# A change to a kernel

A Trainium2 kernel in Tile for eight cores. Each change is traced through the code before it is run; then its result is given, and at the end why.

## The inputs

From the reference program:

~~~python
D_MODEL = 2048
BATCH = 1
SEQ = 512
DEPTH = 1
N_HEADS_A = 8
HEAD_DIM_A = 128
D_A = N_HEADS_A * HEAD_DIM_A
MOBA_BLOCK = 256
MOBA_TOPK = 3
Q_CHUNK = 32
N_BUCKETS = 32
MAX_DISTANCE = 128
N_HEADS_B = 8
QK_DIM_B = 128
V_DIM_B = 128
D_B_QK = N_HEADS_B * QK_DIM_B
D_B = N_HEADS_B * V_DIM_B
RET_CHUNK = 128
ROT_BASE = 10000.0
D_PLE = 256
EPS = 1e-6
SPLIT_SIZES = (D_A, D_A, D_A, D_A, D_B_QK, D_B_QK, D_B, D_B, D_MODEL, D_MODEL)
D_IN = sum(SPLIT_SIZES)
kernel_name = 'hybrid_moba_retention_gated_block'
_drawn_inputs = setup_float32
def setup_float32(seed: int = 0) -> dict:
    key = jax.random.key(0)
    ks = jax.random.split(key, 13)
    f32 = jnp.float32
    nrm = lambda k, shape, s: jax.random.normal(k, shape, f32) * s
    return {
        'x': nrm(ks[0], (BATCH, SEQ, D_MODEL), 1.0),
        'p': nrm(ks[1], (DEPTH, BATCH, SEQ, D_PLE), 1.0),
        'g_mix': 1.0 + nrm(ks[2], (DEPTH, D_MODEL), 0.02),
        'w_in': nrm(ks[3], (DEPTH, D_MODEL, D_IN), D_MODEL ** -0.5),
        'w_a': nrm(ks[4], (DEPTH, D_A, D_MODEL), D_A ** -0.5),
        'w_b': nrm(ks[5], (DEPTH, D_B, D_MODEL), D_B ** -0.5),
        'w_out': nrm(ks[6], (DEPTH, D_MODEL, D_MODEL), D_MODEL ** -0.5),
        'g_ple': 1.0 + nrm(ks[7], (DEPTH, D_MODEL), 0.02),
        'w_ple_gate': nrm(ks[8], (DEPTH, D_MODEL, D_MODEL), D_MODEL ** -0.5),
        'w_ple_proj': nrm(ks[9], (DEPTH, D_PLE, D_MODEL), D_PLE ** -0.5),
        'rel_bias': nrm(ks[10], (N_BUCKETS, N_HEADS_A), 0.5),
        'g_final': 1.0 + nrm(ks[11], (D_MODEL,), 0.02),
    }
def setup_float32(seed=0):
    import zlib
    import numpy as np
    out = dict(_drawn_inputs(seed))
    spreads = {}
    factors = {'g_mix': 4.705, 'g_ple': 8.0, 'rel_bias': 3.112, 'g_final': 2.905}
    for name, (base, spread) in spreads.items():
        noise = np.random.default_rng([zlib.crc32(name.encode()), seed]).standard_normal(out[name].shape)
        drawn = base * np.exp(spread * noise) if base else spread * noise
        out[name] = __import__('jax').numpy.asarray(drawn.astype(out[name].dtype))
    for name, factor in factors.items():
        out[name] = (out[name] * factor).astype(out[name].dtype)
    return out
def setup_inputs():
    return {k: jnp.asarray(v).astype(jnp.bfloat16) for k, v in setup_float32(0).items()}
~~~

## The kernel

This version passes the check below. Parts that the changes do not touch are left out, as marked.

~~~python
import math
import ml_dtypes
import numpy as np
from concourse import bass, mybir
BF = mybir.dt.bfloat16
F32 = mybir.dt.float32
AF = mybir.ActivationFunctionType
ALU = mybir.AluOpType
AX = mybir.AxisListType
EIGHT = ("core_a", "core_b", "hbm")
S = 512
D = 2048
H = 8
EPS = 1e-6
MASKED = -3.0e38
def input_shard_spec():
    return {
        "x": (None, None, EIGHT),
        "g_mix": (None, EIGHT),
# ... lines 20 to 24 left out
        "rel_bias": (None, EIGHT),
        "g_ple": (None, EIGHT),
        "g_final": (EIGHT,),
    }
def _t5_bucket(n):
    nf = np.maximum(n, 1).astype(np.float32)
    large = 16 + (np.log(nf / np.float32(16)) / np.float32(math.log(8.0)) * np.float32(16)).astype(np.int32)
    return np.where(n < 16, n, np.minimum(large, 31))
def _tables():
    bf = ml_dtypes.bfloat16
    ident = np.eye(128, dtype=np.float32)
    perm = np.zeros((128, 128), np.float32)
    for i in range(64):
        perm[2 * i + 1, 2 * i] = -1.0
        perm[2 * i, 2 * i + 1] = 1.0
    theta = (1.0 / (10000.0 ** np.linspace(0.0, 1.0, 64, dtype=np.float32))).astype(np.float32)
    ang = (np.arange(S, dtype=np.float32)[:, None] * theta[None, :]).astype(np.float64)
    cos = np.repeat(np.cos(ang).T, 2, axis=0)
    sin = np.repeat(np.sin(ang).T, 2, axis=0)
    lg = np.log(1.0 - 2.0 ** (-5.0 - np.arange(H)))
    diff = np.arange(S)[None, :] - np.arange(128)[:, None]
    dec = np.where(diff >= 0, np.exp(np.maximum(diff, 0)[None] * lg[:, None, None]), 0.0) * 128 ** -0.5
    dist = 511 - np.arange(640)
    hot = np.zeros((32, 640), np.float32)
    for u in range(512):
        hot[_t5_bucket(np.array(dist[u]))[()], u] = 1.0
    neg = np.where(dist >= 0, 0.0, MASKED).astype(np.float32)[None, :]
    return dict(
        ident=ident.astype(bf),
        flip=ident[::-1].copy().astype(bf),
        perm=perm.astype(bf),
        cos=cos.astype(bf),
        sin=sin.astype(bf),
        dec=dec.astype(bf),
        hot=hot.astype(bf),
        neg=neg.astype(bf),
    )
def kernel(tc, ins, outs):
    nc = tc.nc
    tab = {k: nc.inline_tensor(v, name="tab_" + k) for k, v in _tables().items()}
    with (
        tc.tile_pool(name="sb", bufs=1) as sb,
        tc.tile_pool(name="wk", bufs=2) as wk,
        tc.tile_pool(name="ps", bufs=1, space=bass.MemoryType.PSUM) as ps,
# ... lines 69 to 81 stand in the diff
        _Body(tc, ins, outs[0], tab, sb, wk, ps, sh).run()
class _Body:
    def __init__(self, tc, ins, out, tab, sb, wk, ps, sh):
        self.tc, self.ins, self.out, self.tab = tc, ins, out, tab
        self.sb, self.wk, self.ps, self.sh = sb, wk, ps, sh
    def run(self):
        tc, nc, ins, out, tab = self.tc, self.tc.nc, self.ins, self.out, self.tab
        sb, wk, ps, sh = self.sb, self.wk, self.ps, self.sh
        V, A, G, T = nc.vector, nc.scalar, nc.gpsimd, nc.tensor
        w_in = ins["w_in"]
        HALF = [slice(0, 256), slice(256, 512)]
        def mm_tile(name):
            return ps.tile([128, 512], F32, name=name, tag="mm", bufs=5)
        def tp_tile(name):
            return ps.tile([128, 1024], BF, name=name, tag="tp", bufs=2)
        def o_tile(name):
            return ps.tile([128, 512], F32, name=name, tag="o", bufs=1)
        def f512(name, n=512):
            return wk.tile([128, n], F32, name=name, tag="f512", bufs=4)
# ... lines 101 to 115 stand in the diff
            src = w_in[0, :, bass.ds(pid * 256 + 8192, 256)].rearrange("(r j p) c -> j p r c", j=2, p=128)
            eng.dma_start(out=w_ga[j][:], in_=src[j])
        def load_w(name, col, width):
            t = sb.tile([128, 16, width], BF, name=name, tag=name)
            nc.sync.dma_start(
                out=t[:], in_=w_in[0, :, bass.ds(pid * width + col, width)].rearrange("(k p) c -> p k c", p=128)
            )
            return t
        def load_c(name, tag, src):
            t = sb.tile([128, 8, 256], BF, name=name, tag=tag)
            nc.sync.dma_start(out=t[:], in_=src.rearrange("(k p) c -> p k c", p=128))
            return t
        load_ga(0, nc.sync)
        hot = sb.tile([32, 640], BF, name="hot")
        nc.sync.dma_start(out=hot[:], in_=tab["hot"][:, :])
        relb = sb.tile([32, 1], BF, name="relb")
        nc.sync.dma_start(out=relb[:], in_=ins["rel_bias"][:, :])
        neg = sb.tile([1, 640], BF, name="neg")
        nc.sync.dma_start(out=neg[:], in_=tab["neg"][:, :])
        flip = sb.tile([128, 128], BF, name="flip")
        nc.sync.dma_start(out=flip[:], in_=tab["flip"][:, :])
        perm = sb.tile([128, 128], BF, name="perm")
        nc.sync.dma_start(out=perm[:], in_=tab["perm"][:, :])
        gplr = sb.tile([2, 128], BF, name="gplr")
        nc.sync.dma_start(out=gplr[:], in_=ins["g_ple"][0, :].rearrange("(k p) -> k p", p=128))
        load_ga(1, nc.sync)
        warm = sb.tile([128, 256], BF, name="warm")
        G.memset(warm[:], 0.0)
        ones_b = sb.tile([128, 128], BF, name="ones_b")
        G.memset(ones_b[:], 1.0)
        wact = sb.tile([128, 4], F32, name="wact")
# ... lines 147 to 161 stand in the diff
            def parted(pattern):
                sem = free.pop(0)
                sent = []
                def send(dst, src):
                    sent.append((dst, cc.remote_dma_broadcast_einops(dst, src, remote_sem=sem, repeat=pattern)))
                def wait():
                    cc.wait_inc(sem, sum(n for _, n in sent), acquire=[d for d, _ in sent])
                return send, wait
            def gather(dst, src, pattern="R p c -> S p R c"):
                send, wait = parted(pattern)
                send(dst, src)
                wait()
            p_warm = o_tile("p_warm")
            def warm_up(n):
                for _ in range(n):
# ... lines 177 to 188 stand in the diff
                pts.append(pt)
                for j in range(2):
                    for t in range(2):
                        T.transpose(
                            pt[:, j * 256 + t * 128 : j * 256 + t * 128 + 128],
# ... lines 194 to 212 stand in the diff
            p_b2 = mm_tile("p_b2")
            T.matmul(p_b2[0:1, 0:128], relb[:], hot[:, 512:640], start=True, stop=True)
            bvec = sb.tile([1, 640], BF, name="bvec")
            V.tensor_tensor(bvec[:, 0:512], p_b[0:1, :], neg[:, 0:512], ALU.add)
            V.tensor_tensor(bvec[:, 512:640], p_b2[0:1, 0:128], neg[:, 512:640], ALU.add)
            bflip = sb.tile([128, 512], BF, name="bflip")
# ... lines 219 to 227 stand in the diff
            sin = sb.tile([128, S], BF, name="sin")
            nc.sync.dma_start(out=sin[:], in_=tab["sin"][:, :])
            w_kb = load_w("w_kb", 5120, 128)
            w_zb = load_w("w_zb", 7168, 128)
            w_v = sb.tile([128, 16, 2, 128], BF, name="w_v", tag="w_v")
            for j, col in enumerate((2048, 6144)):
                nc.sync.dma_start(
                    out=w_v[:, :, j, :],
                    in_=w_in[0, :, bass.ds(pid * 128 + col, 128)].rearrange("(k p) c -> p k c", p=128),
                )
            dec = sb.tile([128, S], BF, name="dec")
            nc.sync.dma_start(out=dec[:], in_=tab["dec"][bass.ds(pid, 1), :, :].rearrange("o p c -> (o p) c"))
            p_sb = sb.tile([128, 4, 256], BF, name="p_sb")
            nc.sync.dma_start(out=p_sb[:], in_=ins["p"][0, 0, :, :].rearrange("(t p) c -> p t c", p=128))
            wp = sb.tile([128, 2, 256], BF, name="wp")
            nc.sync.dma_start(out=wp[:], in_=ins["w_ple_proj"][0, :, :].rearrange("(k p) c -> p k c", p=128))
            gfin = sb.tile([128, 256], BF, name="gfin")
            nc.sync.dma_start(out=gfin[:], in_=ins["g_final"][None, :].to_broadcast([128, 256]))
            w_za = load_w("w_za", 3072, 128)
            w_gb = load_w("w_gb", 10240, 256)
            p_ga = [[mm_tile("p_ga00"), mm_tile("p_ga01")], [mm_tile("p_ga10"), mm_tile("p_ga11")]]
            def ga_mm(i, h):
                for r in range(8):
                    for j in range(2):
# ... lines 252 to 258 stand in the diff
            ga_mm(0, 0)
# ... lines 260 to 273 stand in the diff
            p_R = o_tile("p_R")
            for i in range(2):
                T.matmul(
                    p_R[:], ones_b[:], diag[:, i].rearrange("p t c -> p (t c)"), start=(i == 0), stop=(i == 1)
                )
            R = sb.tile([128, S], F32, name="R")
            V.tensor_copy(R[:], p_R[:])
            Rq = sb.tile([128, S], F32, name="Rq")
            A.mul(Rq[:], R[:], 128 ** -0.5)
            t_g = [sb.tile([128, 2, S], BF, name=f"t_g{i}") for i in range(2)]
            def sig(dst, p, r):
                g = f512("gtmp", r.shape[-1])
                V.tensor_tensor(g[:], p, r, ALU.mult)
                A.activation(dst, g[:], AF.Tanh, scale=0.5)
            ga_mm(1, 1)
            for h in range(2):
                for j in range(2):
                    sig(t_g[0][:, j, HALF[h]], p_ga[h][j][:, 0:256], R[:, HALF[h]])
            def proj(w, name, lo=0):
                p = mm_tile(name)
                for k in range(16):
                    T.matmul(p[:], w[:, k, lo : lo + 128], xT(k), start=(k == 0), stop=(k == 15))
                return p
            def split(p, scale, name):
                f = f512(name + "_f")
                V.tensor_tensor(f[:], p[:], scale[:], ALU.mult)
                hi = sb.tile([128, S], BF, name=name + "_hi")
                A.copy(hi[:], f[:])
                lo = sb.tile([128, S], BF, name=name + "_lo")
                V.tensor_tensor(lo[:], f[:], hi[:], ALU.subtract)
                return hi, lo
            qa_hi, qa_lo = split(proj(w_qa, "p_qa"), Rq, "qa")
            ka_hi, ka_lo = split(proj(w_ka, "p_ka"), R, "ka")
            p_qb = proj(w_qb, "p_qb")
            qb = sb.tile([128, S], BF, name="qb", tag="qb")
            V.tensor_tensor(qb[:], p_qb[:], R[:], ALU.mult)
            p_bias = o_tile("p_bias")
            T.matmul(p_bias[:], flip[:], bflip[:], start=True, stop=True)
            bias = sb.tile([128, 512], F32, name="bias", tag="x_sb")
            A.copy(bias[:], p_bias[:])
            pe, sm = [None] * 4, [None] * 4
            def soft_in(t):
                n = 128 * (t + 1)
                p = mm_tile(f"p_s{t}")
                qs = slice(t * 128, t * 128 + 128)
                T.matmul(p[:, 0:n], qa_hi[:, qs], ka_hi[:, 0:n], start=True, stop=False)
                T.matmul(p[:, 0:n], qa_hi[:, qs], ka_lo[:, 0:n], start=False, stop=False)
                T.matmul(p[:, 0:n], qa_lo[:, qs], ka_hi[:, 0:n], start=False, stop=True)
                s = f512("s_sb")
                V.tensor_tensor(s[:, 0:n], p[:, 0:n], bias[:, 384 - 128 * t : 512], ALU.add)
                nmx = sb.tile([128, 1], F32, name=f"nmx{t}")
                V.tensor_reduce(nmx[:], s[:, 0:n], AX.X, ALU.max, negate=True)
                pe[t] = b512(f"pe{t}", [128, 512])
                sm[t] = sb.tile([128, 1], F32, name=f"sm{t}")
                A.activation(pe[t][:, 0:n], s[:, 0:n], AF.Exp, bias=nmx[:], accum_out=sm[t][:])
            pn = [sb.tile([128, 512], BF, name=f"pn{t}", tag=f"pn{t}") for t in range(4)]
            pT_a = [sb.tile([128, 4, 128], BF, name=f"pT_a{t}") for t in range(4)]
            def soft_out(t):
                n = 128 * (t + 1)
                rs = sb.tile([128, 1], F32, name=f"rs{t}")
                V.reciprocal(rs[:], sm[t][:])
                V.tensor_scalar(pn[t][:, 0:n], pe[t][:, 0:n], rs[:], None, ALU.mult)
            def trans_a(t):
                pt = tp_tile(f"ptp{t}")
                for j in range(t + 1):
                    T.transpose(pt[:, j * 128 : j * 128 + 128], pn[t][:, j * 128 : j * 128 + 128], ident[:])
                A.copy(pT_a[t][:, 0 : t + 1, :].rearrange("p j c -> p (j c)"), pt[:, 0 : 128 * (t + 1)])
            def rotate(q, name):
                t1 = b512("rt1", [128, S])
                V.tensor_tensor(t1[:], q[:], cos[:], ALU.mult)
                pp = o_tile("pp_" + name)
                T.matmul(pp[:], perm[:], q[:], start=True, stop=True)
                t2 = b512("rt2", [128, S])
                V.tensor_tensor(t2[:], pp[:], sin[:], ALU.mult)
                r = sb.tile([128, S], BF, name=name)
                V.tensor_tensor(r[:], t1[:], t2[:], ALU.add)
                return r
            soft_in(0)
            soft_in(1)
            p_kb = proj(w_kb, "p_kb")
            soft_out(0)
            soft_out(1)
            qbT = rotate(qb, "qbT")
            soft_in(2)
            soft_in(3)
            trans_a(0)
            trans_a(1)
            kb = sb.tile([128, S], BF, name="kb", tag="kb")
            V.tensor_tensor(kb[:], p_kb[:], R[:], ALU.mult)
            wa = load_c("wa", "w_ga0", ins["w_a"][0, :, :])
            wb = load_c("wb", "w_ga1", ins["w_b"][0, :, :])
            w_o = [
                load_c(f"w_o{i}", t, ins["w_out"][0, 1024 * i : 1024 * i + 1024, :])
                for i, t in enumerate(("w_qa", "w_ka"))
            ]
            p_zb = proj(w_zb, "p_zb")
            soft_out(2)
            soft_out(3)
# ... lines 372 to 386 stand in the diff
            def proj_v(t):
                p = mm_tile(f"p_v{t}")
# ... lines 389 to 395 stand in the diff
                    )
                A.activation(v_sb[t][:].rearrange("p j c -> p (j c)"), p[:, 0:256], AF.Copy, scale=r1[:, t : t + 1])
            pT_b = [sb.tile([128, 512], BF, name=f"pT_b{j}", tag=f"pT_b{j}") for j in range(4)]
            def scores_b(j):
                n = 512 - 128 * j
                p = mm_tile(f"p_sb{j}")
# ... lines 402 to 415 stand in the diff
                    T.transpose(
                        ptp[:, k * 512 + t * 128 : k * 512 + t * 128 + 128],
                        p_sb[:, t, k * 128 : k * 128 + 128],
                        ident[:],
                    )
            A.copy(pT[:].rearrange("p k c -> p (k c)"), ptp[:])
            gpl = sb.tile([128, 2], F32, name="gpl")
            ptg = tp_tile("ptg")
            T.transpose(ptg[:, 0:2], gplr[:], ident[0:2, 0:2])
            V.tensor_scalar(gpl[:], ptg[:, 0:2], 0.5 * D ** 0.5, None, ALU.mult)
            proj_v(3)
            w_g = sb.tile([128, 16, 256], BF, name="w_g", tag="w_v")
            nc.sync.dma_start(out=w_g[:], in_=ins["w_ple_gate"][0, :, :].rearrange("(k p) c -> p k c", p=128))
            pw = sb.tile([128, 4, 256], F32, name="pw", tag="w_qb")
            def pw_tile(t):
                p = mm_tile(f"p_pw{t}")
                for k in range(2):
                    T.matmul(
# ... lines 434 to 442 stand in the diff
                    T.matmul(
                        p_ob[:, t * 128 : t * 128 + 128],
                        pT_b[j][:, t * 128 : t * 128 + 128],
                        v_sb[j][:, 1, :],
                        start=(j == 0),
                        stop=(j == t),
                    )
            sso = sb.tile([128, 4], F32, name="sso")
            for t in range(4):
                junk = wk.tile([128, 128], BF, name="junko", tag="junko")
                A.activation(junk[:], p_ob[:, t * 128 : t * 128 + 128], AF.Square, accum_out=sso[:, t : t + 1])
            ro = sb.tile([128, 4], F32, name="ro")
            sso2 = sb.tile([128, 4], F32, name="sso2")
            V.tensor_scalar(sso2[:], sso[:], 128 * EPS, None, ALU.add)
            G.tensor_tensor(ro[:], sso2[:], mhalf[:], ALU.pow)
            on = sb.tile([128, 4, 128], BF, name="on")
            for t in range(4):
                V.tensor_scalar(on[:, t, :], p_ob[:, t * 128 : t * 128 + 128], ro[:, t : t + 1], None, ALU.mult)
            p_ya = o_tile("p_ya")
            for t in range(4):
                for j in range(t + 1):
                    T.matmul(
                        p_ya[:, t * 128 : t * 128 + 128],
                        v_sb[j][:, 0, :],
                        pT_a[t][:, j, :],
# ... lines 468 to 608 stand in the diff
                V.scalar_tensor_tensor(fs[:, 0:n], x3[:], D ** 0.5, gfin[:, lo:hi], ALU.mult, ALU.mult)
                send(dst.bitcast(U16), fs[:].bitcast(U16))
            p_gt = [None] * 4
            def gate_in(t):
                p_gt[t] = mm_tile(f"p_gt{t}")
                gate_mm(t, p_gt[t], 0, 256)
            def gate_end(t):
                gate_out(t, p_gt[t], 0, 256, sh["f"][t][:, 0:8, :], gather)
            r3 = [sb.tile([128, 1], F32, name=f"r3{t}") for t in range(4)]
            def rms3(t):
                f = sh["f"][t]
                sr = sb.tile([128, 1], F32, name=f"fsr{t}")
                if t < 3:
                    V.tensor_reduce(sr[:], f[:, :, 256:258].bitcast(F32).rearrange("p r c -> p (r c)"), AX.X, ALU.add)
                else:
                    V.tensor_reduce(
                        sr[:], f[:, :, :, 128:130].bitcast(F32).rearrange("p j r c -> p j (r c)"), AX.XY, ALU.add
                    )
# ... lines 627 to 684 stand in the diff
            final(3)
~~~

## The check

Each version is built for the chip and then run in the instruction-level simulator with its race detector on. The run must end, and the outputs must be finite and agree with the reference within bounds. A version can fail by a data race, a semaphore race, a deadlock, NaN or inf, wrong values, a read of memory that it has not written, or a refusal by the build. The simulator fills memory that was never written with NaN and refuses most reads of bytes that still belong to an earlier tile. Tile gives a tile its slot at its first write; tiles of one tag take their slots in the order in which the code first writes them, while other ready work may be reordered; a deadlock over slots is found when the kernel is built. The race detector takes semaphore waits and drains, with what follows from them, as order. Queue order serves between TensorE's matmuls and transposes, except in the row-tile case below; on another engine it does not order a compute instruction's write after an earlier compute instruction's read, whatever the distance. It also counts as data races, when nothing orders them, two engines on one PSUM bank and 32-partition quadrant, reads included; two matmuls from different row tiles of one tiling mode into one bank and quadrant; and two Pool instructions in which different Q7 cores both read or both write the same 16 partitions, the cores being counted from each operand's start partition. A wait on an engine's compute instruction covers its earlier compute instructions. Most reads of SBUF or PSUM bytes last written under another tensor's name are refused, padding included.

## Change 1, to the kernel above

~~~diff
--- before.py
+++ after.py
@@ -69,13 +69,12 @@
         tc.manual_schedule(),
     ):
         sh = dict(
-            xT=[sb.tile([128, 8, S], BF, name=f"xT{j}") for j in range(2)],
-            ssq=[sb.tile([128, 9, 4], F32, name="ssq_all")],
+            xT=[sb.tile([128, 8, S], BF, name="xT0"), sb.tile([128, 8, 8 + S], BF, name="xT1")],
             ya=[sb.tile([128, 8, S], BF, name="ya_all")],
             yb=[sb.tile([128, 8, S], BF, name="yb_all")],
-            m=[sb.tile([128, 8, 256], BF, name=f"m_all{i}") for i in range(4)],
-            x2=[sb.tile([128, 8, 256], BF, name=f"x_all{i}") for i in range(4)],
-            s2=[sb.tile([128, 9, 2], F32, name=f"s_all{h}") for h in range(2)],
+            m=[sb.tile([128, 2, 8, 128], BF, name=f"m_all{t}") for t in range(4)],
+            x2=[sb.tile([128, 2, 8, 128], BF, name=f"x_all{t}") for t in range(4)],
+            s2=[sb.tile([128, 9], F32, name=f"s_all{t}") for t in range(4)],
             f=[sb.tile([128, 9, 258], BF, name=f"f_all{t}") for t in range(3)]
             + [sb.tile([128, 2, 9, 130], BF, name="f_all3")],
         )
@@ -101,15 +100,16 @@
         def b512(name, shape, dt=BF):
             return wk.tile(shape, dt, name=name, tag="b512", bufs=6)
         x_sb = sb.tile([128, 4, 256], BF, name="x_sb", tag="x_sb")
+        gmr = sb.tile([2, 128], BF, name="gmr")
         for h in range(2):
             A.dma_start(
                 out=x_sb[:, 2 * h : 2 * h + 2, :],
                 in_=ins["x"][0, HALF[h], :].rearrange("(t p) c -> p t c", p=128),
             )
+            if h == 0:
+                A.dma_start(out=gmr[:], in_=ins["g_mix"][0, :].rearrange("(k p) -> k p", p=128))
         ident = sb.tile([128, 128], BF, name="ident")
         nc.sync.dma_start(out=ident[:], in_=tab["ident"][:, :])
-        gmr = sb.tile([2, 128], BF, name="gmr")
-        A.dma_start(out=gmr[:], in_=ins["g_mix"][0, :].rearrange("(k p) -> k p", p=128))
         pid = nc.sync.partition_id()
         w_ga = [sb.tile([128, 8, 256], BF, name=f"w_ga{j}", tag=f"w_ga{j}") for j in range(2)]
         def load_ga(j, eng):
@@ -147,15 +147,14 @@
         A.activation(wact[:], warm[:, 0:4], AF.Tanh)
         mhalf = sb.tile([128, 4], F32, name="mhalf")
         V.memset(mhalf[:], -0.5)
-        V.memset(sh["ssq"][0][:, 8, :], D * EPS)
-        for h in range(2):
-            V.memset(sh["s2"][h][:, 8, :], D * EPS)
+        for t in range(4):
+            V.memset(sh["s2"][t][:, 8:9], D * EPS)
         for t in range(3):
             V.memset(sh["f"][t][:, 8, 256:258].bitcast(F32), D * EPS)
         V.memset(sh["f"][3][:, 0, 8, 128:130].bitcast(F32), D * EPS)
         V.memset(sh["f"][3][:, 1, 8, 128:130].bitcast(F32), 0.0)
         cc_ctx = tc.collective(
-            replica_groups=[list(range(8))], shared_outs=[t[:] for ts in sh.values() for t in ts], sems=19
+            replica_groups=[list(range(8))], shared_outs=[t[:] for ts in sh.values() for t in ts], sems=22
         )
         with cc_ctx as cc:
             free = list(cc.sems)
@@ -177,12 +176,10 @@
                     T.matmul(p_warm[:, 0:256], warm[:, 0:128], warm[:], start=True, stop=True)
             warm_up(9)
             gm = sb.tile([128, 2], F32, name="gm")
-            pg = tp_tile("pgm")
-            T.transpose(pg[:, 0:2], gmr[:], ident[0:2, 0:2])
-            V.tensor_scalar(gm[:], pg[:, 0:2], D ** 0.5, None, ALU.mult)
-            xs_own = sb.tile([128, 2, S], BF, name="xs_own", tag="xs_own")
+            U16 = mybir.dt.uint16
+            xs0 = sb.tile([128, S], BF, name="xs0")
+            xs1 = sb.tile([128, 8 + S], BF, name="xs1")
             xoT = sb.tile([128, 2, S], BF, name="xoT")
-            ssq = sb.tile([128, 4], F32, name="ssq")
             pts = []
             for h in range(2):
                 pt = tp_tile(f"pt{h}")
@@ -194,19 +191,26 @@
                             x_sb[:, 2 * h + t, j * 128 : j * 128 + 128],
                             ident[:],
                         )
-                V.tensor_scalar(xs_own[:, 0, HALF[h]], pt[:, 0:256], gm[:, 0:1], None, ALU.mult)
-                gather(sh["xT"][0][:, :, HALF[h]], xs_own[:, 0, HALF[h]])
-                for t in range(2):
+                if h == 0:
+                    pg = ps.tile([128, 1024], BF, name="pgm", tag="o", bufs=1)
+                    T.transpose(pg[:, 0:2], gmr[:], ident[0:2, 0:2])
+                    V.tensor_scalar(gm[:], pg[:, 0:2], D ** 0.5, None, ALU.mult)
+                V.tensor_scalar(xs0[:, HALF[h]], pt[:, 0:256], gm[:, 0:1], None, ALU.mult)
+                gather(sh["xT"][0][:, :, HALF[h]], xs0[:, HALF[h]])
+                for t in range(2 * h, 2 * h + 2):
                     junk = b512("junk", [128, 256])
-                    A.activation(junk[:], x_sb[:, 2 * h + t, :], AF.Square, accum_out=ssq[:, 2 * h + t : 2 * h + t + 1])
-            gather(sh["ssq"][0][:, 0:8, :], ssq[:])
+                    A.activation(
+                        junk[:], x_sb[:, t, :], AF.Square, accum_out=xs1[:, 2 * t : 2 * t + 2].bitcast(F32)
+                    )
+            A.copy(xoT[:, :, HALF[0]], pts[0][:, 0:512].rearrange("p (j c) -> p j c", j=2))
             for h in range(2):
-                A.activation(xs_own[:, 1, HALF[h]], pts[h][:, 256:512], AF.Copy, scale=gm[:, 1:2])
-                gather(sh["xT"][1][:, :, HALF[h]], xs_own[:, 1, HALF[h]])
-            for h in range(2):
-                A.copy(xoT[:, :, HALF[h]], pts[h][:, 0:512].rearrange("p (j c) -> p j c", j=2))
-            def xT(k):
-                return sh["xT"][k % 2][:, k // 2, :]
+                lo, hi = (0, 264) if h == 0 else (264, 520)
+                A.activation(xs1[:, 8 + h * 256 : 264 + h * 256], pts[h][:, 256:512], AF.Copy, scale=gm[:, 1:2])
+                gather(sh["xT"][1][:, :, lo:hi].bitcast(U16), xs1[:, lo:hi].bitcast(U16))
+            A.copy(xoT[:, :, HALF[1]], pts[1][:, 0:512].rearrange("p (j c) -> p j c", j=2))
+            def xT(k, lo=0, hi=S):
+                o = 8 * (k % 2)
+                return sh["xT"][k % 2][:, k // 2, o + lo : o + hi]
             warm_up(8)
             p_b = mm_tile("p_b")
             T.matmul(p_b[0:1, :], relb[:], hot[:, 0:512], start=True, stop=True)
@@ -219,9 +223,9 @@
             src = bvec[0:1, 0:512]
             src = bass.AP(tensor=src.tensor, offset=src.offset, ap=[list(src.ap[0]), [1, 128], [1, 512]])
             warm_up(4)
+            nc.sync.dma_start(out=bflip[:], in_=src)
             w_qa = load_w("w_qa", 0, 128)
             w_ka = load_w("w_ka", 1024, 128)
-            nc.sync.dma_start(out=bflip[:], in_=src)
             w_qb = load_w("w_qb", 4096, 128)
             cos = sb.tile([128, S], BF, name="cos")
             nc.sync.dma_start(out=cos[:], in_=tab["cos"][:, :])
@@ -252,7 +256,7 @@
                         T.matmul(
                             p_ga[h][j][:, 0:256],
                             w_ga[i][:, r, j * 128 : j * 128 + 128],
-                            sh["xT"][i][:, r, HALF[h]],
+                            xT(2 * r + i, h * 256, h * 256 + 256),
                             start=(i == 0 and r == 0),
                             stop=(i == 1 and r == 7),
                         )
@@ -260,14 +264,16 @@
             ga_mm(0, 1)
             ga_mm(1, 0)
             ms = sb.tile([128, 4], F32, name="ms")
-            V.tensor_reduce(ms[:], sh["ssq"][0][:].rearrange("p r t -> p t r"), AX.X, ALU.add)
+            V.tensor_reduce(ms[:], sh["xT"][1][:, :, 0:8].bitcast(F32).rearrange("p r t -> p t r"), AX.X, ALU.add)
+            ms2 = sb.tile([128, 4], F32, name="ms2")
+            V.tensor_scalar(ms2[:], ms[:], D * EPS, None, ALU.add)
             r1 = sb.tile([128, 4], F32, name="r1")
-            G.tensor_tensor(r1[:], ms[:], mhalf[:], ALU.pow)
+            G.tensor_tensor(r1[:], ms2[:], mhalf[:], ALU.pow)
             r1h = sb.tile([128, 4], BF, name="r1h")
             V.tensor_copy(r1h[:], r1[:])
             r1l = sb.tile([128, 4], F32, name="r1l")
             V.tensor_tensor(r1l[:], r1[:], r1h[:], ALU.subtract)
-            diag = sb.tile([128, 2, 4, 128], BF, name="diag")
+            diag = sb.tile([128, 2, 4, 128], BF, name="diag", tag="diag")
             for t in range(4):
                 V.tensor_scalar(diag[:, 0, t, :], ident[:], r1[:, t : t + 1], None, ALU.mult)
                 V.tensor_scalar(diag[:, 1, t, :], ident[:], r1l[:, t : t + 1], None, ALU.mult)
@@ -372,15 +378,13 @@
             kbT = rotate(kb, "kbT")
             trans_a(2)
             trans_a(3)
-            zs = [sb.tile([128, S], BF, name=f"zs{i}") for i in range(2)]
+            zs_b = sb.tile([128, S], BF, name="zs_b")
             def silu_in(p, sl):
                 z = f512("ztmp", sl.stop - sl.start)
                 V.tensor_tensor(z[:], p[:, sl], R[:, sl], ALU.mult)
                 th = f512("zth", sl.stop - sl.start)
                 A.activation(th[:], z[:], AF.Tanh, scale=0.5)
                 return z, th
-            def silu_out(i, sl, z, th):
-                V.scalar_tensor_tensor(zs[i][:, sl], th[:], 1.0, z[:], ALU.add, ALU.mult)
             ALL = slice(0, 512)
             zb = silu_in(p_zb, ALL)
             v_sb = [sb.tile([128, 2, 128], BF, name=f"v_sb{t}") for t in range(4)]
@@ -389,7 +393,7 @@
                 for k in range(16):
                     T.matmul(
                         p[:, 0:256],
-                        xT(k)[:, t * 128 : t * 128 + 128],
+                        xT(k, t * 128, t * 128 + 128),
                         w_v[:, k, :, :].rearrange("p j c -> p (j c)"),
                         start=(k == 0),
                         stop=(k == 15),
@@ -402,14 +406,14 @@
                 T.matmul(p[:, 0:n], kbT[:, j * 128 : j * 128 + 128], qbT[:, j * 128 : 512], start=True, stop=True)
                 V.tensor_tensor(pT_b[j][:, 128 * j : 512], p[:, 0:n], dec[:, 0:n], ALU.mult)
             proj_v(0)
-            silu_out(1, ALL, *zb)
+            V.scalar_tensor_tensor(zs_b[:], zb[1][:], 1.0, zb[0][:], ALU.add, ALU.mult)
             proj_v(1)
             scores_b(0)
             scores_b(1)
             proj_v(2)
             scores_b(2)
             scores_b(3)
-            pT = sb.tile([128, 2, S], BF, name="pT", tag="xs_own")
+            pT = sb.tile([128, 2, S], BF, name="pT", tag="diag")
             ptp = tp_tile("ptp_p")
             for k in range(2):
                 for t in range(4):
@@ -434,9 +438,6 @@
                         p[:, 0:256], pT[:, k, t * 128 : t * 128 + 128], wp[:, k, :], start=(k == 0), stop=(k == 1)
                     )
                 A.mul(pw[:, t, :], p[:, 0:256], 0.5)
-            p_za = mm_tile("p_za")
-            for k in range(4):
-                T.matmul(p_za[:], w_za[:, k, :], xT(k), start=(k == 0), stop=False)
             p_ob = mm_tile("p_ob")
             for t in range(4):
                 for j in range(t + 1):
@@ -468,141 +469,119 @@
                         start=(j == 0),
                         stop=(j == t),
                     )
-            for k in range(4, 14):
-                T.matmul(p_za[:], w_za[:, k, :], xT(k), start=False, stop=False)
-            pob = tp_tile("pob")
-            for t in range(4):
-                T.transpose(pob[:, t * 128 : t * 128 + 128], on[:, t, :], ident[:])
-            for k in range(14, 16):
-                T.matmul(p_za[:], w_za[:, k, :], xT(k), start=False, stop=(k == 15))
+            p_za = mm_tile("p_za")
+            for k in range(16):
+                T.matmul(p_za[:], w_za[:, k, :], xT(k), start=(k == 0), stop=(k == 15))
+                if k == 11:
+                    pob = tp_tile("pob")
+                    for t in range(4):
+                        T.transpose(pob[:, t * 128 : t * 128 + 128], on[:, t, :], ident[:])
             y = [sb.tile([128, S], BF, name=f"y{i}", tag=("qb", "kb")[i]) for i in range(2)]
             ysend = [parted("R p c -> S p R c") for _ in range(2)]
-            def y_out(i, p, c, h):
-                V.scalar_tensor_tensor(y[i][:, HALF[h]], p[:, HALF[h]], c, zs[i][:, HALF[h]], ALU.mult, ALU.mult)
-                ysend[h][0](sh[("ya", "yb")[i]][0][:, :, HALF[h]], y[i][:, HALF[h]])
-            y_out(1, pob, 0.5 * 128 ** 0.5, 0)
-            y_out(1, pob, 0.5 * 128 ** 0.5, 1)
-            za = [silu_in(p_za, HALF[h]) for h in range(2)]
             for h in range(2):
-                silu_out(0, HALF[h], *za[h])
-                y_out(0, p_ya, 0.5, h)
+                V.scalar_tensor_tensor(
+                    y[1][:, HALF[h]], pob[:, HALF[h]], 0.5 * 128 ** 0.5, zs_b[:, HALF[h]], ALU.mult, ALU.mult
+                )
+                ysend[h][0](sh["yb"][0][:, :, HALF[h]], y[1][:, HALF[h]])
+            for h in range(2):
+                z, th = silu_in(p_za, HALF[h])
+                zy = f512("zy", 256)
+                V.scalar_tensor_tensor(zy[:], z[:], 0.5, p_ya[:, HALF[h]], ALU.mult, ALU.mult)
+                V.scalar_tensor_tensor(y[0][:, HALF[h]], th[:], 1.0, zy[:], ALU.add, ALU.mult)
+                ysend[h][0](sh["ya"][0][:, :, HALF[h]], y[0][:, HALF[h]])
                 ysend[h][1]()
-            def gb(h):
+            def rows(t):
+                return slice(t * 128, t * 128 + 128)
+            def gb(t, between=None):
+                p = [mm_tile(f"p_gb{t}{j}") for j in range(2)]
                 for j in range(2):
-                    p = mm_tile(f"p_gb{h}{j}")
                     for k in range(16):
                         T.matmul(
-                            p[:, 0:256],
+                            p[j][:, 0:128],
                             w_gb[:, k, j * 128 : j * 128 + 128],
-                            xT(k)[:, HALF[h]],
+                            xT(k, t * 128, t * 128 + 128),
                             start=(k == 0),
                             stop=(k == 15),
                         )
-                    sig(t_g[1][:, j, HALF[h]], p[:, 0:256], R[:, HALF[h]])
-            def branch(p, w, yy, h, j):
-                for k in range(8):
-                    T.matmul(
-                        p[:, j * 256 : j * 256 + 256],
-                        w[:, k, j * 128 : j * 128 + 128],
-                        yy[:, k, HALF[h]],
-                        start=(k == 0),
-                        stop=(k == 7),
-                    )
-            def merge(h, between=()):
+                    sig(t_g[1][:, j, rows(t)], p[j][:, 0:128], R[:, rows(t)])
+            def merge(t):
                 send, wait = parted("R p c -> S p R c")
-                p_a = mm_tile(f"p_a{h}")
-                p_b = mm_tile(f"p_bm{h}")
+                pp = [mm_tile(f"p_a{t}"), mm_tile(f"p_bm{t}")]
                 for j in range(2):
-                    cs = slice(j * 256, j * 256 + 256)
-                    branch(p_b, wb, sh["yb"][0], h, j)
-                    tb = f512("tb", 256)
-                    V.scalar_tensor_tensor(tb[:], t_g[1][:, j, HALF[h]], 1.0, p_b[:, cs], ALU.add, ALU.mult)
-                    branch(p_a, wa, sh["ya"][0], h, j)
-                    ta = f512("ta", 256)
-                    V.scalar_tensor_tensor(ta[:], t_g[0][:, j, HALF[h]], 1.0, p_a[:, cs], ALU.add, ALU.mult)
-                    m = sb.tile([128, 256], BF, name=f"m{h}{j}")
-                    V.tensor_tensor(m[:], ta[:], tb[:], ALU.add)
-                    send(sh["m"][2 * h + j][:], m[:])
-                    if j == 0:
-                        for f in between:
-                            f(0)
+                    tt = [None, None]
+                    for i, w, yy in ((1, wb, sh["yb"][0]), (0, wa, sh["ya"][0])):
+                        p = pp[i][:, j * 128 : j * 128 + 128]
+                        for k in range(8):
+                            T.matmul(
+                                p, w[:, k, j * 128 : j * 128 + 128], yy[:, k, rows(t)], start=(k == 0), stop=(k == 7)
+                            )
+                        tt[i] = f512("tt", 128)
+                        V.scalar_tensor_tensor(tt[i][:], t_g[i][:, j, rows(t)], 1.0, p, ALU.add, ALU.mult)
+                    m = sb.tile([128, 128], BF, name=f"m{t}{j}")
+                    V.tensor_tensor(m[:], tt[0][:], tt[1][:], ALU.add)
+                    send(sh["m"][t][:, j], m[:])
                 wait()
-            x2T = [sb.tile([128, 2, 256], BF, name=f"x2T{h}", tag=f"pn{h}") for h in range(2)]
-            sq = [sb.tile([128, 2, 256], BF, name=f"sq{h}", tag=f"pT_b{h}") for h in range(2)]
-            def outproj(h, j, send, parts=1):
-                p = mm_tile(f"p_x2{h}{j}")[:, 0:256]
-                for i in range(2):
-                    for r in range(8):
-                        k = 2 * r + i
-                        T.matmul(
-                            p,
-                            w_o[k // 8][:, k % 8, j * 128 : j * 128 + 128],
-                            sh["m"][2 * h + i][:, r, :],
-                            start=(i == 0 and r == 0),
-                            stop=(i == 1 and r == 7),
-                        )
-                xf = f512("xf", 256)
-                xs = sb.tile([128, 256], BF, name=f"xs{h}{j}")
-                n = 256 // parts
-                for u in range(parts):
-                    c = slice(u * n, u * n + n)
-                    cx = slice(h * 256 + u * n, h * 256 + u * n + n)
-                    V.scalar_tensor_tensor(xf[:, c], p[:, c], 0.5, xoT[:, j, cx], ALU.mult, ALU.add)
-                    V.tensor_scalar(xs[:, c], xf[:, c], gpl[:, j : j + 1], None, ALU.mult)
-                    send(sh["x2"][2 * h + j][:, :, c], xs[:, c])
-                A.activation(sq[h][:, j, :], xf[:], AF.Square)
-                V.tensor_copy(x2T[h][:, j, :], xf[:])
-            def sums2(h):
-                p = mm_tile(f"p_ss{h}")
-                for u in range(2):
-                    for j in range(2):
-                        T.matmul(
-                            p[:, u : u + 1],
-                            sq[h][:, j, u * 128 : u * 128 + 128],
-                            ones_b[:, 0:1],
-                            start=(j == 0),
-                            stop=(j == 1),
-                        )
-                s2 = sb.tile([128, 2], F32, name=f"s2{h}")
-                V.tensor_copy(s2[:], p[:, 0:2])
-                gather(sh["s2"][h][:, 0:8, :], s2[:])
-            r2 = [sb.tile([128, 2], F32, name=f"r2{h}") for h in range(2)]
-            def rms2(h):
-                sr = sb.tile([128, 2], F32, name=f"sr{h}")
-                V.tensor_reduce(sr[:], sh["s2"][h][:].rearrange("p r c -> p c r"), AX.X, ALU.add)
-                G.tensor_tensor(r2[h][:], sr[:], mhalf[:, 0:2], ALU.pow)
-            xr = [sb.tile([128, 2, 256], BF, name=f"xr{h}", tag=f"pn{h + 2}") for h in range(2)]
-            def rows2(h):
-                pt = tp_tile(f"ptx2{h}")
-                for u in range(2):
-                    for j in range(2):
-                        T.transpose(
-                            pt[:, u * 256 + j * 128 : u * 256 + j * 128 + 128],
-                            x2T[h][:, j, u * 128 : u * 128 + 128],
-                            ident[:],
-                        )
-                A.copy(xr[h][:].rearrange("p u c -> p (u c)"), pt[:, 0:512])
+            xq = [sb.tile([128, 4, 128], BF, name=f"xq{t}", tag=f"pn{t}") for t in range(4)]
+            x2T = [t[:, 0:2] for t in xq]
+            sq = [t[:, 2:4] for t in xq]
+            def outproj(t):
+                send, wait = parted("R p c -> S p R c")
+                pp = [mm_tile(f"p_x2{t}{j}") for j in range(2)]
+                for j in range(2):
+                    p = pp[j][:, 0:128]
+                    for i in range(2):
+                        for r in range(8):
+                            k = 2 * r + i
+                            T.matmul(
+                                p,
+                                w_o[k // 8][:, k % 8, j * 128 : j * 128 + 128],
+                                sh["m"][t][:, i, r, :],
+                                start=(i == 0 and r == 0),
+                                stop=(i == 1 and r == 7),
+                            )
+                    xf = f512("xf", 128)
+                    xs = sb.tile([128, 128], BF, name=f"xs{t}{j}")
+                    V.scalar_tensor_tensor(xf[:], p, 0.5, xoT[:, j, rows(t)], ALU.mult, ALU.add)
+                    V.tensor_scalar(xs[:], xf[:], gpl[:, j : j + 1], None, ALU.mult)
+                    send(sh["x2"][t][:, j], xs[:])
+                    A.activation(sq[t][:, j, :], xf[:], AF.Square)
+                    V.tensor_copy(x2T[t][:, j, :], xf[:])
+                wait()
+            xr = [sb.tile([128, 512], BF, name=f"xr{t}", tag=f"pT_b{t}")[:, 0:256] for t in range(4)]
+            def sums2(t):
+                p = mm_tile(f"p_ss{t}")
+                for j in range(2):
+                    T.matmul(p[:, 0:1], sq[t][:, j, :], ones_b[:, 0:1], start=(j == 0), stop=(j == 1))
+                s2 = sb.tile([128, 1], F32, name=f"s2{t}")
+                V.tensor_copy(s2[:], p[:, 0:1])
+                gather(sh["s2"][t][:, 0:8].rearrange("p (r c) -> p r c", c=1), s2[:])
+                pt = tp_tile(f"ptx2{t}")
+                for j in range(2):
+                    T.transpose(pt[:, j * 128 : j * 128 + 128], x2T[t][:, j, :], ident[:])
+                A.copy(xr[t], pt[:, 0:256])
+            r2 = [sb.tile([128, 1], F32, name=f"r2{t}") for t in range(4)]
+            def rms2(t):
+                sr = sb.tile([128, 1], F32, name=f"sr{t}")
+                V.tensor_reduce(sr[:], sh["s2"][t][:], AX.X, ALU.add)
+                G.tensor_tensor(r2[t][:], sr[:], mhalf[:, 0:1], ALU.pow)
             def gate_mm(t, p, lo, hi):
-                h, u = t // 2, t % 2
                 for i in range(2):
                     for r in range(8):
                         T.matmul(
                             p[:, lo:hi],
-                            sh["x2"][2 * h + i][:, r, u * 128 : u * 128 + 128],
+                            sh["x2"][t][:, i, r, :],
                             w_g[:, 2 * r + i, lo:hi],
                             start=(i == 0 and r == 0),
                             stop=(i == 1 and r == 7),
                         )
-            U16 = mybir.dt.uint16
             def gate_out(t, p, lo, hi, dst, send):
-                h, u = t // 2, t % 2
                 n = hi - lo
                 th = b512("th", [128, n], F32)
-                A.activation(th[:], p[:, lo:hi], AF.Tanh, scale=r2[h][:, u : u + 1])
+                A.activation(th[:], p[:, lo:hi], AF.Tanh, scale=r2[t][:])
                 uu = b512("uu", [128, n], F32)
                 V.scalar_tensor_tensor(uu[:], th[:], 1.0, pw[:, t, lo:hi], ALU.add, ALU.mult)
                 x3 = b512("x3", [128, n], F32)
-                V.tensor_tensor(x3[:], uu[:], xr[h][:, u, lo:hi], ALU.add)
+                V.tensor_tensor(x3[:], uu[:], xr[t][:, lo:hi], ALU.add)
                 fs = sb.tile([128, n + 2], BF, name=f"fs{t}_{lo}")
                 junk = b512("junk3", [128, n])
                 A.activation(junk[:], x3[:], AF.Square, accum_out=fs[:, n : n + 2].bitcast(F32))
@@ -627,58 +606,58 @@
                 G.tensor_tensor(r3[t][:], sr[:], mhalf[:, 0:1], ALU.pow)
             def final(t):
                 f = sh["f"][t]
-                o = sb.tile([128, 8, 256], BF, name=f"o_sb{t}", tag=("w_za", "w_zb")[t % 2])
-                rows = slice(t * 128, t * 128 + 128)
+                o = sb.tile([128, 8, 256], BF, name=f"o_sb{t}", tag=("w_za", "w_zb", "w_kb")[t % 3])
                 if t < 3:
                     src, dst = f[:, 0:8, 0:256], o[:]
                 else:
                     src = f[:, :, 0:8, 0:128].rearrange("p j r c -> p r j c")
                     dst = o[:].rearrange("p r (j c) -> p r j c", j=2)
                 V.tensor_scalar(dst[:, 0:3], src[:, 0:3], r3[t][:], None, ALU.mult)
-                A.activation(dst[:, 6:8], src[:, 6:8], AF.Copy, scale=r3[t][:])
-                V.tensor_scalar(dst[:, 3:6], src[:, 3:6], r3[t][:], None, ALU.mult)
-                if t < 3:
-                    nc.sync.dma_start(out=out[0, rows, :], in_=o[:].rearrange("p r c -> p (r c)"))
-                else:
-                    nc.sync.dma_start(out=out[0, rows, 0:768], in_=o[:, 0:3].rearrange("p r c -> p (r c)"))
-                    A.dma_start(out=out[0, rows, 1536:2048], in_=o[:, 6:8].rearrange("p r c -> p (r c)"))
-                    nc.sync.dma_start(out=out[0, rows, 768:1536], in_=o[:, 3:6].rearrange("p r c -> p (r c)"))
+                A.activation(dst[:, 5:8], src[:, 5:8], AF.Copy, scale=r3[t][:])
+                V.tensor_scalar(dst[:, 3:5], src[:, 3:5], r3[t][:], None, ALU.mult)
+                nc.sync.dma_start(out=out[0, rows(t), 0:768], in_=o[:, 0:3].rearrange("p r c -> p (r c)"))
+                A.dma_start(out=out[0, rows(t), 1280:2048], in_=o[:, 5:8].rearrange("p r c -> p (r c)"))
+                nc.sync.dma_start(out=out[0, rows(t), 768:1280], in_=o[:, 3:5].rearrange("p r c -> p (r c)"))
             gb(0)
+            gb(1)
             merge(0)
             pw_tile(0)
+            gb(2)
+            merge(1)
             pw_tile(1)
-            gb(1)
-            send0, wait0 = parted("R p c -> S p R c")
-            outproj(0, 0, send0)
-            outproj(0, 1, send0)
-            wait0()
-            merge(1, (sums2, rows2))
+            outproj(0)
+            gb(3)
+            sums2(0)
+            merge(2)
             rms2(0)
+            outproj(1)
             gate_in(0)
+            sums2(1)
             gate_end(0)
+            merge(3)
+            rms2(1)
             pw_tile(2)
+            outproj(2)
+            gate_in(1)
+            sums2(2)
+            gate_end(1)
+            rms3(0)
+            outproj(3)
+            rms2(2)
+            gate_in(2)
+            sums2(3)
             pw_tile(3)
-            send1, wait1 = parted("R p c -> S p R c")
-            outproj(1, 0, send1)
-            rms3(0)
-            outproj(1, 1, send1, 2)
-            wait1()
             final(0)
-            gate_in(1)
-            sums2(1)
-            rms2(1)
-            gate_end(1)
-            rows2(1)
-            gate_in(2)
             gate_end(2)
+            rms2(3)
             rms3(1)
-            final(1)
             send3, wait3 = parted("R p c -> S p R c")
             for j in range(2):
                 p3 = mm_tile(f"p_gt3{j}")
                 gate_mm(3, p3, 128 * j, 128 * j + 128)
                 gate_out(3, p3, 128 * j, 128 * j + 128, sh["f"][3][:, j, 0:8, :], send3)
             wait3()
+            final(1)
             rms3(2)
             final(2)
             rms3(3)
~~~

### Trace

1. Hunks in order.
 - Shared tiles: xT1 becomes [128,8,520] and ssq goes; m and x2 become [128,2,8,128] per t; s2 becomes [128,9] per t.
 - gmr loads between the two x halves.
 - Memsets follow s2; sems go from 19 to 22.
 - pgm moves from tag "tp" to tag "o" (bufs=1); xs_own splits into xs0 and xs1 with the statistics in front; xT(k, lo, hi) is new.
 - The bflip DMA is issued earlier.
 - ms reads the xT1 prefix and ms2 adds D*EPS; diag gets a tag, which pT takes.
 - zs shrinks to zs_b; p_za moves after p_ya; y is rewritten.
 - gb, merge, outproj, sums2, rms2 and gate_mm run per 128-row tile; xq sits in pn{t}, xr in pT_b{t}.
 - final uses three tags and three stores; the driver order is new.

2. Semaphores: does `free.pop(0)` run dry? Old calls: xT0 2, ssq 1, xT1 2, ysend 2, merge 2, send0/send1 2, s2 2, gate_end 3, send3 1, total 17 of 19, so two were spare. New: xT0 2, xT1 2, ysend 2, merge 4, outproj 4, sums2 4, gate_end 3, send3 1, total 22 of 22. The last pop takes the last one. Each parted call has its own semaphore and one wait, so no wait can be met by another call's increments.

3. The statistics prefix. `accum_out=xs1[:, 2 * t : 2 * t + 2].bitcast(F32)` fills BF columns 0:2, 2:4, 4:6 and 6:8 for t=0..3. Is column 7 written before it is sent? All four activations are written in the first h loop; the xT1 sends come in the later loop. With h=0, lo,hi = 0,264: eight statistics columns and the 256 written at 8:264. With h=1, 264:520 is sent after the write at 264:520. Every byte sent is written under xs1. The tail write and the first send are disjoint.

4. Reading it. `sh["xT"][1][:, :, 0:8].bitcast(F32)` is [128,8,4]; the row pitch is 1040 B, a multiple of 4. The reduction gives [128,4], and ms2 adds the D*EPS that the removed ninth row supplied. xT(15,384,512) takes index 7, columns 392:520, inside 520. xT(14) takes o=0 in xT0's 512. ga_mm's `xT(2 * r + i, ...)` gives sh["xT"][i][:, r], as before. The values agree.

5. pgm in tag "o". `p_warm = o_tile("p_warm")` is first written by `warm_up(9)`. pgm is first written in the h=0 trip, and `warm_up(8)` and `warm_up(4)` write p_warm again further down. Can the one slot serve both? p_warm is free only after its last accessor, the final matmul of warm_up(4). Taken strictly in written order, the pgm transpose would stand ahead of that matmul on TensorE and never get the slot.

6. Is there a true dependency cycle? The warm_up matmuls read only `warm`, filled by `G.memset(warm[:], 0.0)`; nothing reads p_warm in the printed lines. None of the 12 later matmuls needs gm, pgm or a gather. By the stated rule, only first writes within a tag keep code order, and other ready work may move. The 12 matmuls are not first writes and are ready, so they can go first; p_warm is then released, and pgm gets the slot. The dependency graph has no cycle. `tc.manual_schedule()` leaves doubt about how far the builder reorders, and this remains the risk of the version.

7. Other uses of "o": p_R comes after pgm's only read, `V.tensor_scalar(gm[:], pg[:, 0:2], ...)`. pgm is 1024 × 2 = 2048 B, one bank; 5 + 2 + 1 = 8 banks. In "tp", pt0 and pt1 now hold both slots until their last reads, the h=0 xs1 activation and the second xoT copy, and the next tp tile is in trans_a.

8. Slot orders in "mm" (5): gb takes two, merge two, outproj two, sums2 one. p_gt0 is held over sums2(1) only; p_gt2 over sums2(3) and pw_tile(3). Each holder's reader precedes the need for a sixth slot. In f512 (4), trip h=0 takes z, th, zy; h=1 takes the fourth for z, then th reuses the first z's slot after zy read it. That order has no cycle.

9. Tag sizes: diag is 2×4×128×2 = 2048 B and pT 2×512×2 = 2048 B; diag's last read is p_R, long before pT. xq is 4×128×2 = 1024 B, as pn; xr takes pT_b's 1024 B and reads only 0:256, which `A.copy(xr[t], pt[:, 0:256])` writes. o_sb is 4096 B, as w_kb at 16×128×2. pn is last read in trans_a, pT_b in p_ob, both before reuse. xs0 plus xs1 is 2064 B against xs_own's 2048 B, while the pT/diag sharing and one fewer zs offset the rest.

10. Values: y[0] = (th+1)·(0.5·z·p_ya), the former product regrouped. Each of those Vector instructions has one PSUM input, which the Trainium skill's PSUM page allows. merge multiplies (t_g+1) by each branch, and m[t][:, j] is read as `sh["m"][t][:, i, r, :]` with k=2r+i, consistent with the sender's 256-column slice. x2 follows the same indexing in gate_mm. s2 has eight gathered columns plus the memset column 8.

11. Accumulation: pp[i] holds j=0 and j=1 in disjoint columns of one bank. The j=1 start clears bits over the bank, but j=0 is already complete, and the Trainium skill's PSUM page says bits are cleared and not data. Vector's read of j=0 against TensorE's j=1 write shares the bank, and the pool's dependency tracking orders it.

12. Driver order: sums2(t) follows outproj(t), rms2(t) precedes gate_end(t), pw_tile(t) precedes its gate_out, and rms3(t) precedes final(t). gb(3) precedes merge(3). No read comes before its producer.

13. Balance: data, indices, semaphores and tags close. The riskiest access is pgm's first write into p_warm's only slot; it closes on the later warm_up matmuls being ready without gm. A slot deadlock is the leading alternative. The forecast is a pass.

Verdict before the run: it passes the check (chance of passing: 64 in 100).

### Result

The version deadlocked.

~~~text
concourse.bass_interp.DeadlockException: Deadlock detected!
Tile pgm_189 (needed by I-190, InstMatmult from kernel.py::196) is waiting for a slot of tag 'o' of pool 'ps' (bufs=1); all of that tag's slots are held by p_warm_170.
If the tiles on a line above must be live at the same time, raise bufs= for their tag or give some of them another tag.
Core 0, ins I-191, InstTensorScalarPtr from kernel.py::197 deadlocked waiting for instruction I-190, InstMatmult from kernel.py::196 to complete in instruction I-191
Core 0, ins I-192, InstTensorScalarPtr from kernel.py::198 deadlocked waiting for instruction I-191, InstTensorScalarPtr from kernel.py::197 to complete in instruction I-192
Core 0, ins I-193, InstRemoteDMABroadcastHostgenTriggerAnt from kernel.py::165 deadlocked waiting for instruction I-192, InstTensorScalarPtr from kernel.py::198 to complete in instruction I-193
Core 0, ins I-194, InstRemoteWaitInc from kernel.py::167 deadlocked waiting for instruction I-193, InstRemoteDMABroadcastHostgenTriggerAnt from kernel.py::165 to complete in instruction I-194
Core 0, ins I-200, InstMatmult from kernel.py::189 deadlocked waiting for instruction I-190, InstMatmult from kernel.py::196 to start in instruction I-200
Core 0, ins I-201, InstMatmult from kernel.py::189 deadlocked waiting for instruction I-200, InstMatmult from kernel.py::189 to start in instruction I-201
Core 0, ins I-202, InstMatmult from kernel.py::189 deadlocked waiting for instruction I-200, InstMatmult from kernel.py::189 to start in instruction I-202
Core 0, ins I-203, InstMatmult from kernel.py::18
~~~

## Trying a fix

Step 5 found this: pgm_189, first written by I-190, waits for tag 'o' (bufs=1), held by p_warm_170; warm-up matmul I-200 waits behind I-190. Step 6's reordering does not happen. pgm needs a slot outside 'o'; 'mm' is unused then and equally large, while 'tp' would delay pt1.

~~~diff
--- before.py
+++ after.py
@@ -193,5 +193,5 @@
                         )
                 if h == 0:
-                    pg = ps.tile([128, 1024], BF, name="pgm", tag="o", bufs=1)
+                    pg = ps.tile([128, 1024], BF, name="pgm", tag="mm", bufs=5)
                     T.transpose(pg[:, 0:2], gmr[:], ident[0:2, 0:2])
                     V.tensor_scalar(gm[:], pg[:, 0:2], D ** 0.5, None, ALU.mult)
~~~

pgm takes the first of five empty mm slots and is released once gm is computed, so no later warm-up matmul stands between it and its slot. p_b, p_b2 and the four p_ga tiles follow; pgm and p_b are read before the sixth and seventh mm tiles need their slots. Banks stay at eight. The remaining risk is a later slot cycle or a race that this deadlock hid; the traced orders show none. Chance of passing: 86 in 100.

The patched version passed the check.

The run confirms that leaving tag 'o' ends the deadlock; the patched version was not run on a chip. The cause's "warm-up matmul I-200" is false: I-200 comes from line 189, a transpose of pt1. The patch cures the fault and keeps the early load of gmr and the pgm transpose behind those of pt0. It gives up pgm's place in 'o' and briefly takes one of five 'mm' slots. Moving p_warm to another tag would be another place; that is untested.

## Why change 1 failed

A slot is released only after its holder's last accessor, and that is Tile's release rule. p_warm's last accessor is the final matmul of `warm_up(4)`. The blocked transposes wait for one another "to start", so TensorE work is kept in written order, likely by `tc.manual_schedule()`. Before the change pgm stood in "tp", and no other "o" tile was first written between the printed warm-up calls.

On a chip. The build stops while the instructions are being ordered, so no program exists and nothing reaches a chip.

The trace in hindsight. Step 6 went wrong. Step 5 had the cycle complete: "the pgm transpose would stand ahead of that matmul on TensorE and never get the slot." Step 6 dismissed it with "are ready, so they can go first", assuming that ready matmuls would be moved ahead of a blocked one. It named `tc.manual_schedule()` and then treated it as mere doubt; written order on TensorE was the reading to test. The kernel before the change pointed the same way: after p_warm, its next printed `o_tile`, `p_R`, is written after all the warm_up calls shown.

Step 13 repeated the error. Step 10 says that each of the Vector instructions has one PSUM input; the one that writes y[0] from th and zy has none, which the rule also allows. Step 9 forms no total for the space, though its 2064 B is right. Step 2's count of 22 semaphores is right, and the patched version passed with it.

To carry over. When a tile moves into another tag in a kernel under `tc.manual_schedule()`, find which tiles hold the tag's slots at its first write, and the last access of each in written order. If no slot is free and the last access of every holder stands after the new tile's first write on the same engine, or depends on that write, expect a slot deadlock, even where no data connects them.
